# A change to a kernel

A Trainium2 kernel in Tile. Each change is traced through the code before it is run; then its result is given, and at the end why.

## The inputs

From the reference program:

~~~python
D_MODEL = 1024
BATCH = 1
SEQ = 1024
DEPTH = 1
DEC_BATCH = 8
DEC_SEQ = 16
PAST_LEN = 512
CHUNK = 64
LEFT_CHUNKS = 8
BAND = LEFT_CHUNKS * CHUNK
N_HEADS = 16
HEAD_DIM = 64
ATTN_WIDTH = N_HEADS * HEAD_DIM
ATTN_SCALE = HEAD_DIM ** -0.5
MAX_REL = 128
LRU_WIDTH = 1024
LRU_BLOCKS = 16
LRU_BLOCK = LRU_WIDTH // LRU_BLOCKS
CONV_W = 4
LRU_C = 8.0
PEER_HEADS = 8
N_KEYS = 128
N_EXPERTS = N_KEYS * N_KEYS
D_KEY = 256
HALF_KEY = D_KEY // 2
TOPK_HALF = 16
TOPK = 16
TOKEN_BLOCK = 128
EPS = 1e-6
NEG_INF = -1e30
IN_COLS = 3 * ATTN_WIDTH + 2 * LRU_WIDTH + 2 * D_MODEL
SPLITS = (ATTN_WIDTH, 2 * ATTN_WIDTH, 3 * ATTN_WIDTH, 3 * ATTN_WIDTH + LRU_WIDTH,
          3 * ATTN_WIDTH + 2 * LRU_WIDTH, 3 * ATTN_WIDTH + 2 * LRU_WIDTH + D_MODEL)
kernel_name = 'hybrid_stream_band_rglru_peer'
~~~

The reference program's inputs, by name, type and shape:

~~~text
x_prompt: float32 [1, 1024, 1024]
x_sample: float32 [8, 16, 1024]
cache_k: float32 [1, 8, 512, 16, 64]
cache_v: float32 [1, 8, 512, 16, 64]
state_conv: float32 [1, 8, 3, 1024]
state_lru: float32 [1, 8, 1024]
norm_mix: float32 [1, 1024]
w_in: float32 [1, 1024, 7168]
rel_table: float32 [1, 16, 257]
conv_w: float32 [1, 4, 1024]
conv_b: float32 [1, 1024]
lru_wr: float32 [1, 16, 64, 64]
lru_br: float32 [1, 1024]
lru_wi: float32 [1, 16, 64, 64]
lru_bi: float32 [1, 1024]
lru_lambda: float32 [1, 1024]
w_branch_attn: float32 [1, 1024, 1024]
w_branch_lru: float32 [1, 1024, 1024]
w_out: float32 [1, 1024, 1024]
norm_ffn: float32 [1, 1024]
peer_wq: float32 [1, 1024, 2048]
peer_keys1: float32 [1, 8, 128, 128]
peer_keys2: float32 [1, 8, 128, 128]
peer_u: float32 [1, 16384, 1024]
peer_v: float32 [1, 16384, 1024]
norm_final: float32 [1024]
~~~

## The kernel

This version passes the check below.

~~~python
from collections import deque
from contextlib import ExitStack
import numpy as np
import concourse.bass as bass
import concourse.tile as tile
from concourse import mybir
from concourse._compat import with_exitstack
F32 = mybir.dt.float32
U32 = mybir.dt.uint32
I32 = mybir.dt.int32
U16 = mybir.dt.uint16
F32R = mybir.dt.float32r
F16 = mybir.dt.float16
BF16 = mybir.dt.bfloat16
ACTF = mybir.ActivationFunctionType
ALU = mybir.AluOpType
AX = mybir.AxisListType
D = 1024
KT = 8
NPB = 8
SB = 8
NB = 9
TT = NB * 128
NH = 16
EPS = 1e-6
NEG = -1e30
LOW = -3e38
GELU_A = 0.044715
GELU_C = 0.7978845608028654
CQ, CK, CV, CX, CG, CGA, CGR = (8 * i for i in range(7))
GROUPS = ((0, 1), (2, 3, 4, SB), (5, 6, 7))
DENSE = (3, 4, SB, 7)
GATHER = (0, 1, 2, 5, 6)
ROW_BUFS = 6
RAW_BUFS = 4
S_BUFS = (10, 8, 8)
RATE = (0, 0.4, 1.9)
LO_DVE = (1, 3, 3, 3)
ECH = 4
def r32(ap):
    return ap.bitcast(F32R)
@with_exitstack
def kernel_body(ctx, tc, a):
    nc = tc.nc
    V, S, P, T = nc.vector, nc.scalar, nc.gpsimd, nc.tensor
    const = ctx.enter_context(tc.tile_pool(name="const", bufs=1))
    w_p = ctx.enter_context(tc.tile_pool(name="w", bufs=2))
    g_p = ctx.enter_context(tc.tile_pool(name="g", bufs=ROW_BUFS))
    res_p = ctx.enter_context(tc.tile_pool(name="res", bufs=1))
    sel_p = ctx.enter_context(tc.tile_pool(name="sel", bufs=1))
    tk = ctx.enter_context(tc.tile_pool(name="tk", bufs=1))
    sm_p = ctx.enter_context(tc.tile_pool(name="sm", bufs=4))
    dr_p = ctx.enter_context(tc.tile_pool(name="dr", bufs=1, space=bass.MemoryType.DRAM))
    ps_p = ctx.enter_context(tc.tile_pool(name="ps_p", bufs=2, space=bass.MemoryType.PSUM))
    ps_s = ctx.enter_context(tc.tile_pool(name="ps_s", bufs=3, space=bass.MemoryType.PSUM))
    ident = const.tile([128, 128], F32, name="ident")
    nc.sync.dma_start(ident, a["ident"])
    par = const.tile([128, 9, 8], F32, name="par")
    nc.sync.dma_start(par, a["par"])
    (CW0, CW1, CW2, CW3, C_B, B_R, B_I, LAM, GAIN) = range(9)
    far = const.tile([128, 16], F32, name="far")
    nc.sync.dma_start(far, a["far_p"])
    far_s = const.tile([128, 2], F32, name="far_s")
    nc.sync.dma_start(far_s, a["far_s"])
    iota = const.tile([128, 128], F16, name="iota")
    P.iota(iota, pattern=[[1, 128]], base=0, channel_multiplier=0, allow_small_or_imprecise_dtypes=True)
    xr_last = const.tile([128, 8, 3], F32, name="xr_last")
    h_last = const.tile([128, 8], F32, name="h_last")
    V.memset(xr_last, 0.0)
    V.memset(h_last, 0.0)
    st_conv = const.tile([128, 8, 8, 3], F32, name="st_conv")
    nc.sync.dma_start(st_conv, a["st_conv"])
    st_lru = const.tile([128, 8, 8], F32, name="st_lru")
    nc.sync.dma_start(st_lru, a["st_lru"])
    conv_s = const.tile([128, 8, 8, 3], F32, name="conv_s")
    lru_s = const.tile([128, 8, 8], F32, name="lru_s")
    hb = const.tile([128, 2, 8], F32, name="hb")
    V.tensor_scalar(hb, par[:, B_R:B_I + 1, :], 0.5, None, op0=ALU.mult)
    sp = const.tile([128, 8], F32, name="sp")
    t0 = const.tile([128, 8], F32, name="sp0")
    t1 = const.tile([128, 8], F32, name="sp1")
    t2 = const.tile([128, 8], F32, name="sp2")
    lam = par[:, LAM, :]
    V.tensor_scalar(t0, lam, -1.0, None, op0=ALU.mult)
    V.tensor_tensor(t1, lam, t0, op=ALU.min)
    S.activation(t1, t1, ACTF.Exp)
    V.tensor_scalar(t2, t1, 2.0, None, op0=ALU.add)
    V.reciprocal(t2, t2)
    V.tensor_tensor(t1, t1, t2, op=ALU.mult)
    V.tensor_tensor(t2, t1, t1, op=ALU.mult)
    V.memset(sp, 1.0 / 17.0)
    for n in (15, 13, 11, 9, 7, 5, 3, 1):
        V.tensor_tensor(sp, sp, t2, op=ALU.mult)
        V.tensor_scalar(sp, sp, 1.0 / n, None, op0=ALU.add)
    V.scalar_tensor_tensor(sp, t1, 2.0, sp, op0=ALU.mult, op1=ALU.mult)
    V.scalar_tensor_tensor(sp, t0, 0.0, sp, op0=ALU.max, op1=ALU.add)
    sp4 = const.tile([128, 8], F32, name="sp4")
    V.tensor_scalar(sp4, sp, 4.0, None, op0=ALU.mult)
    sp4n = const.tile([128, 8], F32, name="sp4n")
    V.tensor_scalar(sp4n, sp, -4.0, None, op0=ALU.mult)
    xt_d = {b: dr_p.tile([128, D], F32, name=f"xt_d{b}") for b in range(NB)}
    s_d = {b: dr_p.tile([8, 128, 2, 128], F32, name=f"s_d{b}") for b in range(NB)}
    e_d = {b: dr_p.tile([128, 128], I32, name=f"e_d{b}") for b in GATHER}
    g_d = {b: dr_p.tile([128, 128], F32, name=f"g_d{b}") for b in GATHER}
    tab_d = {b: dr_p.tile([128, 4, 128], F32, name=f"tab_d{b}") for b in DENSE}
    x2_d = {b: dr_p.tile([128, D], F32, name=f"x2_d{b}") for b in range(NB)}
    def rstd_of(ss, q_="", r=None):
        m = sm_p.tile([128, 1], F32, name="rs_m" + q_)
        V.tensor_scalar(m, ss, 1.0 / D, EPS, op0=ALU.mult, op1=ALU.add)
        if r is None:
            r = sm_p.tile([128, 1], F32, name="rs_r" + q_)
        S.activation(r, m, ACTF.Sqrt)
        V.reciprocal(r, r)
        q = sm_p.tile([128, 1], F32, name="rs_q" + q_)
        V.tensor_tensor(q, r, r, op=ALU.mult)
        V.tensor_tensor(q, q, m, op=ALU.mult)
        V.tensor_scalar(q, q, -0.5, 1.5, op0=ALU.mult, op1=ALU.add)
        V.tensor_tensor(r, r, q, op=ALU.mult)
        return r
    def ssq(x, junk, q_=""):
        ss = sm_p.tile([128, 1], F32, name="ss" + q_)
        S.activation(junk, x, ACTF.Square, accum_out=ss)
        return ss
    def split(hi, lo, src, eng):
        S.copy(r32(hi), src)
        eng.tensor_tensor(r32(lo), src, hi, op=ALU.subtract)
    nw = [0]
    phase = [0]
    def load_split(src, hi=None, lo=None, shape=(128, KT, 128)):
        raw = w_p.tile(list(shape), F32, name="raw", tag="raw", bufs=RAW_BUFS)
        nc.sync.dma_start(raw, src)
        if hi is None:
            hi = w_p.tile(list(shape), F32, name="hi", tag="hi")
            lo = w_p.tile(list(shape), F32, name="lo", tag="lo")
        nw[0] += 1
        split(hi, lo, raw, V if nw[0] % LO_DVE[phase[0]] == 0 else P)
        return hi, lo
    def mm3(out, l, r, first, last):
        (lh, ll), (rh, rl) = l, r
        T.matmul(out, r32(lh), r32(rh), start=first, stop=False)
        T.matmul(out, r32(lh), r32(rl), start=False, stop=False)
        T.matmul(out, r32(ll), r32(rh), start=False, stop=last)
    def proj(src, x, Tn):
        hi, lo = load_split(src)
        ps = ps_p.tile([128, Tn], F32, name="pp", tag="pp")
        for k in range(KT):
            mm3(ps, (hi[:, k, :], lo[:, k, :]), (x[:, 0, k, 0:Tn], x[:, 1, k, 0:Tn]), k == 0, k == KT - 1)
        return ps
    def transpose_in(x, dst, c0):
        pt = ps_s.tile([128, 8, 128], F32, name="tr", tag="S")
        for k in range(8):
            T.transpose(pt[:, k, :], x[:, k * 128:(k + 1) * 128], ident)
        split(dst[:, 0, :, c0:c0 + 128], dst[:, 1, :, c0:c0 + 128], pt, V)
    fill = deque()
    def tick(n=1):
        for _ in range(n):
            if fill:
                fill.popleft()()
    def mixer(mp, blocks, t0, rate, after):
        nb = len(blocks)
        Tn = nb * 128
        pb = [b for b in blocks if b < NPB]
        Tp = len(pb) * 128
        samp = SB in blocks
        due = [0.0]
        def scr(shape, name, dt=F32):
            return mp["s"].tile(shape, dt, name=name, tag="s")
        def pair(name):
            return mp["big"].tile([128, 2, KT, Tn], F32, name=name, tag="big")
        def pj(src, x):
            ps = proj(src, x, Tn)
            due[0] += rate
            while due[0] >= 1.0:
                due[0] -= 1.0
                tick()
            return ps
        xn = pair("xn")
        gain = w_p.tile([128, D], F32, name="gain", tag="raw", bufs=RAW_BUFS)
        nc.sync.dma_start(gain, a["norm_mix"].to_broadcast([128, D]))
        for i, b in enumerate(blocks):
            x = w_p.tile([128, D], F32, name="x", tag="hi")
            nc.sync.dma_start(x, a["x"][b])
            xs = w_p.tile([128, D], F32, name="xs", tag="lo")
            r = rstd_of(ssq(x, xs))
            V.scalar_tensor_tensor(xs, x, r, gain, op0=ALU.mult, op1=ALU.mult)
            transpose_in(xs, xn, i * 128)
        ol = pair("ol")
        def lru_in(c):
            ps = pj(a["w_in"][CX + c], xn)
            bd = mp["b"].tile([128, 2, 128], F32, name="bd")
            nc.sync.dma_start(bd, a["lru_bd"][c])
            xr = scr([128, 3 + Tn], "xr")
            xc = scr([128, Tn], "xc")
            V.tensor_copy(xr[:, 0:3], xr_last[:, c, :])
            S.copy(xr[:, 3:3 + Tp], ps[:, 0:Tp])
            if samp:
                xq = sm_p.tile([128, 8, 19], F32, name="xq", bufs=1)
                V.tensor_copy(xq[:, :, 0:3], st_conv[:, c])
                S.copy(xq[:, :, 3:19], ps[:, Tp:Tn].rearrange("p (s t) -> p s t", s=8))
            V.tensor_copy(xr_last[:, c, :], xr[:, Tp:Tp + 3])
            V.tensor_scalar(xc[:, 0:Tp], xr[:, 0:Tp], par[:, CW0, c:c + 1], par[:, C_B, c:c + 1],
                            op0=ALU.mult, op1=ALU.add)
            for i in range(1, 4):
                V.scalar_tensor_tensor(xc[:, 0:Tp], xr[:, i:i + Tp], par[:, CW0 + i, c:c + 1], xc[:, 0:Tp],
                                       op0=ALU.mult, op1=ALU.add)
            if samp:
                V.tensor_copy(conv_s[:, c], xq[:, :, 16:19])
                xcs = xc[:, Tp:Tn].rearrange("p (s t) -> p s t", s=8)
                V.tensor_scalar(xcs, xq[:, :, 0:16], par[:, CW0, c:c + 1], par[:, C_B, c:c + 1],
                                op0=ALU.mult, op1=ALU.add)
                for i in range(1, 4):
                    V.scalar_tensor_tensor(xcs, xq[:, :, i:i + 16], par[:, CW0 + i, c:c + 1], xcs,
                                           op0=ALU.mult, op1=ALU.add)
            return bd, xc
        def lru_gelu(c):
            ps = pj(a["w_in"][CG + c], xn)
            gb = mp["b"].tile([128, Tn], F32, name="gb", tag="qs", bufs=1)
            S.copy(gb, ps)
            q = scr([128, Tn], "gq")
            S.activation(q, gb, ACTF.Square)
            V.tensor_scalar(q, q, GELU_A, 1.0, op0=ALU.mult, op1=ALU.add)
            P.tensor_tensor(q, q, gb, op=ALU.mult)
            S.activation(q, q, ACTF.Tanh, scale=GELU_C)
            V.scalar_tensor_tensor(gb, q, 1.0, gb, op0=ALU.add, op1=ALU.mult)
            return gb
        def lru_gates(c, bd, xc, gb):
            pr = ps_p.tile([128, Tn], F32, name="pp", tag="pp")
            T.matmul(pr, bd[:, 0, :], xc, start=True, stop=True)
            tr = scr([128, Tn], "tr")
            S.activation(tr, pr, ACTF.Tanh, scale=0.5, bias=hb[:, 0, c:c + 1])
            pi = ps_p.tile([128, Tn], F32, name="pp", tag="pp")
            T.matmul(pi, bd[:, 1, :], xc, start=True, stop=True)
            ti = scr([128, Tn], "ti")
            S.activation(ti, pi, ACTF.Tanh, scale=0.5, bias=hb[:, 1, c:c + 1])
            av = scr([128, Tn], "av")
            S.activation(av, tr, ACTF.Exp, scale=sp4n[:, c:c + 1], bias=sp4n[:, c:c + 1])
            S.activation(tr, tr, ACTF.Tanh, scale=sp4[:, c:c + 1], bias=sp4[:, c:c + 1])
            V.scalar_tensor_tensor(xc, ti, 1.0, xc, op0=ALU.add, op1=ALU.mult)
            S.activation(ti, av, ACTF.Square)
            V.scalar_tensor_tensor(tr, ti, 1.0, tr, op0=ALU.add, op1=ALU.mult)
            S.activation(tr, tr, ACTF.Sqrt)
            V.scalar_tensor_tensor(xc, xc, 0.5, tr, op0=ALU.mult, op1=ALU.mult)
            h = ti
            V.tensor_tensor_scan(h[:, 0:Tp], av[:, 0:Tp], xc[:, 0:Tp], h_last[:, c:c + 1],
                                 op0=ALU.mult, op1=ALU.add)
            V.tensor_copy(h_last[:, c:c + 1], h[:, Tp - 1:Tp])
            if samp:
                bs = xc[:, Tp:Tn].rearrange("p (s t) -> p s t", s=8)[:, :, 0:1]
                as_ = av[:, Tp:Tn].rearrange("p (s t) -> p s t", s=8)[:, :, 0:1]
                ah = sm_p.tile([128, 8, 1], F32, name="ah")
                V.tensor_tensor(ah, as_, st_lru[:, c].unsqueeze(2), op=ALU.mult)
                V.tensor_tensor(bs, bs, ah, op=ALU.add)
                V.memset(as_, 0.0)
                V.tensor_tensor_scan(h[:, Tp:Tn], av[:, Tp:Tn], xc[:, Tp:Tn], 0.0,
                                     op0=ALU.mult, op1=ALU.add)
                V.tensor_copy(lru_s[:, c].unsqueeze(2),
                              h[:, Tp:Tn].rearrange("p (s t) -> p s t", s=8)[:, :, 15:16])
            V.scalar_tensor_tensor(h, h, 0.5, gb, op0=ALU.mult, op1=ALU.mult)
            split(ol[:, 0, c, :], ol[:, 1, c, :], h, V)
        st = lru_in(0)
        for c in range(KT):
            nxt = lru_in(c + 1) if c + 1 < KT else None
            lru_gates(c, *st, lru_gelu(c))
            st = nxt
        mr_d = dr_p.tile([KT, 128, Tn], F32, name=f"mr_d{blocks[0]}")
        def gate(col):
            pg = pj(a["w_in"][col], xn)
            tg = scr([128, Tn], "tg")
            S.activation(tg, pg, ACTF.Tanh, scale=0.5)
            return tg
        tgs = deque([gate(CGR), gate(CGR + 1)])
        for c in range(KT):
            tg = tgs.popleft()
            pm = pj(a["w_bl"][c], ol)
            V.scalar_tensor_tensor(tg, tg, 1.0, pm, op0=ALU.add, op1=ALU.mult)
            nc.sync.dma_start(mr_d[c], tg)
            if c + 2 < KT:
                tgs.append(gate(CGR + c + 2))
        oa = pair("oa")
        w0 = max(0, blocks[0] - 4)
        nprev = blocks[0] - w0
        q_d = dr_p.tile([8, 128, 128], F32, name="q_d") if samp else None
        def softmax(s, n, bias, near):
            if n > 512:
                sv, sn = s[:, :, 0:320], s[:, 1, 64:320]
            else:
                sv, sn = s[:, 0, 0:n], s[:, 0, n - near:n]
            V.tensor_tensor(sn, sn, bias, op=ALU.add)
            mx = sm_p.tile([128, 1], F32, name="mx")
            V.tensor_reduce(out=mx, in_=sv, axis=AX.XY if n > 512 else AX.X, op=ALU.max, negate=True)
            p = scr([128, n], "p")
            sm = sm_p.tile([128, 1], F32, name="sum")
            S.activation(p.rearrange("p (a c) -> p a c", a=2) if n > 512 else p, sv, ACTF.Exp, bias=mx,
                         accum_out=sm)
            V.reciprocal(sm, sm)
            S.activation(p, p, ACTF.Copy, scale=sm)
            return p
        def turn(s, p, n):
            pT = scr([128, n // 128, 128], "pT")
            nk = n // 128
            for m in range(2 if nk > 4 else 1):
                n0, n1 = 4 * m, min(4 * m + 4, nk)
                for k in range(n0, n1):
                    T.transpose(s[:, m, (k - n0) * 128:(k - n0 + 1) * 128], p[:, k * 128:(k + 1) * 128], ident)
                S.copy(pT[:, n0:n1, :].rearrange("p k q -> p (k q)"), s[:, m, 0:(n1 - n0) * 128])
            return pT
        def qkv(hp, st):
            c0 = nprev * 128
            def q_():
                pq = pj(a["w_in"][CQ + hp], xn)
                st["q"] = qT = scr([128, Tn], "qT")
                S.activation(qT, pq, ACTF.Copy, scale=0.125)
                if samp:
                    nc.scalar.dma_start(q_d[hp], qT[:, Tp:Tn])
                st["b"] = bias = mp["b"].tile([128, 2, 256], F32, name="bias")
                nc.sync.dma_start(bias, a["bias_p"][2 * hp:2 * hp + 2].rearrange("h p c -> p h c"))
                for e in range(2):
                    V.tensor_scalar(bias[:, e, :], bias[:, e, :], far[:, 2 * hp + e:2 * hp + e + 1], None,
                                    op0=ALU.subtract)
            def store(dst, src, order):
                for i, b in enumerate(blocks):
                    if i == 0 or b != blocks[i - 1] + 1:
                        n = 1
                        while i + n < nb and blocks[i + n] == b + n:
                            n += 1
                        nc.scalar.dma_start(dst(b, n).rearrange(order), src[:, nprev + i:nprev + i + n, :])
            def k_():
                st["k"] = kT = mp["kv"].tile([128, nprev + nb, 128], F32, name="kT")
                if nprev:
                    nc.sync.dma_start(kT[:, 0:nprev, :],
                                      a["k_all"][w0:w0 + nprev, hp].rearrange("b c t -> c b t"))
                pk = pj(a["w_in"][CK + hp], xn)
                S.copy(kT.rearrange("p b t -> p (b t)")[:, c0:c0 + Tn], pk)
                store(lambda b, n: a["k_all"][b:b + n, hp], kT, "b c t -> c b t")
            def v_():
                st["v"] = vv = mp["kv"].tile([128, nprev + nb, 128], F32, name="vv")
                if nprev:
                    nc.sync.dma_start(vv[:, 0:nprev, :],
                                      a["v_all"][w0:w0 + nprev, :, hp, :].rearrange("b t c -> t b c"))
                pv = pj(a["w_in"][CV + hp], xn)
                vT = scr([128, Tn], "vT")
                S.copy(vT, pv)
                pt = ps_p.tile([128, 4, 128], F32, name="tr", tag="pp")
                for i in range(nb):
                    T.transpose(pt[:, i, :], vT[:, i * 128:(i + 1) * 128], ident)
                S.copy(vv[:, nprev:nprev + nb, :], pt[:, 0:nb, :])
                store(lambda b, n: a["v_all"][b:b + n, :, hp, :], vv, "b t c -> t b c")
            return [q_, k_, v_]
        po_of = {}
        def prompt_unit(hp, st, i, b, e):
            kb0 = max(0, b - 4)
            nk = b - kb0 + 1
            n = nk * 128
            ko = (kb0 - w0) * 128
            r0 = 64 * e
            near = min(256, n)
            def first():
                s = ps_s.tile([128, 2, 512], F32, name="S", tag="S")
                nh = 320 if n > 512 else n
                kf = st["k"].rearrange("p b t -> p (b t)")
                for m in range(n // nh):
                    T.matmul(s[:, m, 0:nh], st["q"][r0:r0 + 64, i * 128:(i + 1) * 128],
                             kf[r0:r0 + 64, ko + m * nh:ko + (m + 1) * nh], start=True, stop=True)
                if b >= 4:
                    V.memset(s[64:128, 0, 0:64], NEG)
                return s, softmax(s, n, st["b"][:, e, 256 - near:256], near)
            def second(pT):
                if e == 0:
                    po_of[hp, i] = ps_p.tile([128, 128], F32, name="pp", tag="pp")
                po = po_of[hp, i]
                for k in range(nk):
                    T.matmul(po[r0:r0 + 64, :], st["v"][:, kb0 - w0 + k, r0:r0 + 64], pT[:, k, :],
                             start=(k == 0), stop=(k == nk - 1))
                if e == 1:
                    c1 = slice(i * 128, (i + 1) * 128)
                    split(oa[:, 0, hp, c1], oa[:, 1, hp, c1], po, V)
            return first, lambda s, p: turn(s, p, n), second
        held = {}
        def sample_unit(hg, sq):
            def load():
                if sq == 0:
                    held["k"] = mp["b"].tile([128, 4, 128], F32, name="kns", tag="kns", bufs=1)
                    nc.sync.dma_start(held["k"], a["k_all"][SB, hg * 4:hg * 4 + 4].rearrange("h c t -> c h t"))
                    held["v"] = mp["b"].tile([128, 4, 128], F32, name="vns", tag="vns", bufs=1)
                    nc.sync.dma_start(held["v"], a["v_all"][SB, :, hg * 4:hg * 4 + 4, :])
                    held["q"] = mp["b"].tile([128, 4, 128], F32, name="qs", tag="qs", bufs=1)
                    nc.sync.dma_start(held["q"], q_d[hg * 4:hg * 4 + 4].rearrange("h c t -> c h t"))
                    held["b"] = mp["b"].tile([128, 128], F32, name="bs1", tag="bs1", bufs=1)
                    nc.sync.dma_start(held["b"], a["bias_s1"][hg])
            def first():
                load()
                vns["v"] = held["v"]
                qbd = mp["b"].tile([128, 4, 32], F32, name="qbd")
                P.memset(qbd, 0.0)
                for e in range(2):
                    r0 = slice(64 * e, 64 * e + 64)
                    P.tensor_copy(qbd[r0, :, 16 * e:16 * e + 16], held["q"][r0, :, 16 * sq:16 * sq + 16])
                bs = mp["b"].tile([128, 256], F32, name="bs")
                nc.sync.dma_start(bs[:, 128:256], a["bias_s2"][hg, sq])
                P.tensor_copy(bs[:, 0:128], held["b"])
                V.tensor_scalar(bs, bs, far_s[:, hg:hg + 1], None, op0=ALU.subtract)
                s = ps_s.tile([128, 2, 512], F32, name="S", tag="S")
                for i in range(4):
                    r = slice(32 * i, 32 * i + 32)
                    ck = mp["c"].tile([128, 512], F32, name="ck", tag="c")
                    nc.sync.dma_start(ck, a["cache_k"][sq, hg * 4 + i])
                    for out, kk in ((s[r, 0, 0:320], ck[:, 0:320]), (s[r, 1, 0:192], ck[:, 320:512]),
                                    (s[r, 1, 192:320], held["k"][:, i, :])):
                        T.matmul(out, qbd[:, i, :], kk, start=True, stop=True, tile_position=(0, 32 * i))
                return s, softmax(s, 640, bs, 256)
            vns = {}
            def second(pT):
                po = ps_p.tile([128, 128], F32, name="pp", tag="pp")
                for i in range(4):
                    cv = mp["c"].tile([128, 4, 128], F32, name="cv", tag="c")
                    nc.sync.dma_start(cv, a["cache_v"][sq, hg * 4 + i])
                    for k in range(5):
                        T.matmul(po[32 * i:32 * i + 32, :], pT[:, k, 32 * i:32 * i + 32],
                                 cv[:, k, :] if k < 4 else vns["v"][:, i, :], start=(k == 0), stop=(k == 4),
                                 tile_position=(0, 32 * i))
                ob = scr([128, 128], "ob")
                S.copy(ob, po)
                pt = ps_p.tile([128, 4, 2, 16], F32, name="tr", tag="pp")
                T.transpose(pt.rearrange("p i e q -> p (i e q)"), ob, ident)
                for e in range(2):
                    r0 = slice(64 * e, 64 * e + 64)
                    c1 = slice(Tp + 16 * sq, Tp + 16 * sq + 16)
                    split(oa[r0, 0, hg * 4:hg * 4 + 4, c1], oa[r0, 1, hg * 4:hg * 4 + 4, c1],
                          pt[r0, :, e, :], V)
            return first, lambda s, p: turn(s, p, 640), second
        late = deque()
        def step(unit, between=()):
            old = late.popleft() if len(late) > 1 or unit is None else None
            if old:
                pT = old[0][1](*old[1])
            if unit:
                late.append((unit, unit[0]()))
            for f in between:
                f()
            if old:
                old[0][2](pT)
        tg_d = dr_p.tile([KT, 128, Tn], F32, name=f"tg_d{blocks[0]}")
        def gate_a(c):
            def go():
                nc.sync.dma_start(tg_d[c], gate(CGA + c))
            return go
        st = {}
        for f in qkv(0, st):
            f()
        for hp in range(8):
            units = [prompt_unit(hp, st, i, b, e) for i, b in enumerate(pb) for e in range(2)]
            if samp and hp >= 4:
                units += [sample_unit(0, 2 * (hp - 4)), sample_unit(0, 2 * (hp - 4) + 1)]
            st = {}
            more = deque(qkv(hp + 1, st) if hp < 7 else [gate_a(c) for c in range(2 if samp else KT)])
            n = len(more)
            for i, u in enumerate(units):
                k = (n * (i + 1)) // len(units) - (n * i) // len(units)
                step(u, [more.popleft() for _ in range(k)])
        if samp:
            for sq in range(8):
                step(sample_unit(1, sq), [gate_a(sq)] if sq >= 2 else ())
        while late:
            step(None)
        mg = pair("mg")
        for c in range(KT):
            tg = scr([128, Tn], "tg")
            nc.sync.dma_start(tg, tg_d[c])
            mr = scr([128, Tn], "mr")
            nc.sync.dma_start(mr, mr_d[c])
            pm = pj(a["w_ba"][c], oa)
            V.scalar_tensor_tensor(tg, tg, 1.0, pm, op0=ALU.add, op1=ALU.mult)
            P.tensor_tensor(tg, mr, tg, op=ALU.add)
            split(mg[:, 0, c, :], mg[:, 1, c, :], tg, V)
        xt2 = pair("xt2")
        x2T = []
        for c in range(KT):
            pm = pj(a["w_o"][c], mg)
            x2c = (mp["c"].tile([128, Tn], F32, name="x2c", tag="c") if c < 4 else
                   mp["kv"].tile([128, Tn], F32, name="x2c", tag=("kT", "vv")[c % 2]))
            x2T.append(x2c)
            xT = scr([128, Tn], "xT")
            nc.sync.dma_start(xT, a["xT"][c, :, t0:t0 + Tn])
            V.scalar_tensor_tensor(x2c, pm, 0.5, xT, op0=ALU.mult, op1=ALU.add)
            gc = par[:, GAIN, c:c + 1]
            S.activation(r32(xt2[:, 0, c, :]), x2c, ACTF.Copy, scale=gc)
            V.scalar_tensor_tensor(r32(xt2[:, 1, c, :]), x2c, gc, xt2[:, 0, c, :], op0=ALU.mult, op1=ALU.subtract)
        rs = []
        def tokens(i):
            b = blocks[i]
            pt = ps_s.tile([128, 8, 128], F32, name="tr", tag="S")
            for k in range(8):
                T.transpose(pt[:, k, :], x2T[k][:, i * 128:(i + 1) * 128], ident)
            hs = []
            ss = sm_p.tile([128, 2], F32, name="ss2")
            for m in range(2):
                x2 = scr([128, 512], "x2")
                S.copy(x2, pt[:, 4 * m:4 * m + 4, :].rearrange("p k t -> p (k t)"))
                nc.scalar.dma_start(x2_d[b][:, m * 512:m * 512 + 512], x2)
                sq = scr([128, 512], "sq")
                S.activation(sq, x2, ACTF.Square, accum_out=ss[:, m:m + 1])
                hs.append((x2, sq))
            V.tensor_tensor(ss[:, 0:1], ss[:, 0:1], ss[:, 1:2], op=ALU.add)
            r = mp["b"].tile([128, 1], F32, name=f"r{i}", bufs=1)
            rstd_of(ss[:, 0:1], "", r)
            rs.append(r)
            for m, (x2, xt) in enumerate(hs):
                V.scalar_tensor_tensor(xt, x2, r, gain[:, m * 512:m * 512 + 512], op0=ALU.mult, op1=ALU.mult)
                nc.scalar.dma_start(xt_d[b][:, m * 512:m * 512 + 512], xt)
        def wq(h):
            keys = mp["b"].tile([128, 2, 128], F32, name="keys", tag="bd")
            nc.sync.dma_start(keys, a["keysT"][h])
            qs = []
            for hf in range(2):
                pq = pj(a["wq"][2 * h + hf], xt2)
                q = scr([128, Tn], "pq")
                S.copy(q, pq)
                qs.append(q)
            return keys, qs
        def scores(h, keys, qs):
            for i, b in enumerate(blocks):
                if i % 2 == 0:
                    so = mp["b"].tile([128, 2, 2, 128], F32, name="so", tag=("kns", "vns")[i // 2], bufs=1)
                sc = ps_p.tile([128, 2, 128], F32, name="pp", tag="pp")
                for hf in range(2):
                    T.matmul(sc[:, hf, :], qs[hf][:, i * 128:(i + 1) * 128], keys[:, hf, :], start=True, stop=True)
                S.activation(so[:, i % 2], sc, ACTF.Copy, scale=rs[i])
                nc.scalar.dma_start(s_d[b][h], so[:, i % 2])
        gain = w_p.tile([128, D], F32, name="gain", tag="raw", bufs=RAW_BUFS)
        nc.sync.dma_start(gain, a["norm_ffn"].to_broadcast([128, D]))
        prev = wq(0)
        for i in range(nb):
            tokens(i)
        for h in range(8):
            nxt = wq(h + 1) if h < 7 else None
            scores(h, *prev)
            if h in after:
                after[h]()
            prev = nxt
    def select(b):
        st = {}
        def head(h):
            def go():
                if h == 0:
                    st["v"] = tk.tile([128, 2, 8, 16], F32, name="val")
                    st["i"] = tk.tile([128, 2, 8, 16], U16, name="idx")
                sc = tk.tile([128, 2, 128], F32, name="sc", bufs=2)
                nc.sync.dma_start(sc, s_d[b][h])
                for hf in range(2):
                    v, ix = st["v"][:, hf], st["i"][:, hf]
                    V.max(v[:, h, 0:8], sc[:, hf, :])
                    V.max_index(ix[:, h, 0:8], v[:, h, 0:8], sc[:, hf, :])
                    V.match_replace(sc[:, hf, :], v[:, h, 0:8], sc[:, hf, :], LOW)
                    V.max(v[:, h, 8:16], sc[:, hf, :])
                    V.max_index(ix[:, h, 8:16], v[:, h, 8:16], sc[:, hf, :])
            return go
        def candidates():
            v1, v2 = st["v"][:, 0], st["v"][:, 1]
            st["c"] = cand = tk.tile([128, 8, 64], F32, name="cand")
            for dst, a0, na, nbb in ((0, 0, 1, 16), (16, 1, 3, 8), (40, 4, 4, 4), (56, 8, 8, 1)):
                V.tensor_tensor(
                    cand[:, :, dst:dst + na * nbb].rearrange("p h (a b) -> p h a b", a=na),
                    v1[:, :, a0:a0 + na].unsqueeze(3).to_broadcast([128, 8, na, nbb]),
                    v2[:, :, 0:nbb].unsqueeze(2).to_broadcast([128, 8, na, nbb]), op=ALU.add)
            st["ts"] = tk.tile([128, 8, 16], F32, name="ts")
            st["tp"] = tk.tile([128, 8, 16], U32, name="tp")
        def pick(h0):
            def go():
                ts, tp, cand = st["ts"], st["tp"], st["c"]
                for h in range(h0, h0 + 4):
                    V.max(ts[:, h, 0:8], cand[:, h, :])
                    V.max_index(tp[:, h, 0:8], ts[:, h, 0:8], cand[:, h, :])
                    V.match_replace(cand[:, h, :], ts[:, h, 0:8], cand[:, h, :], LOW)
                    V.max(ts[:, h, 8:16], cand[:, h, :])
                    V.max_index(tp[:, h, 8:16], ts[:, h, 8:16], cand[:, h, :])
            return go
        def ranks():
            tpf = st["tp"].rearrange("p h k -> p (h k)")
            pf = tk.tile([128, 128], F32, name="pf")
            V.tensor_copy(pf, tpf)
            m1 = tk.tile([128, 128], F32, name="m1")
            m2 = tk.tile([128, 128], F32, name="m2")
            m3 = tk.tile([128, 128], F32, name="m3")
            V.tensor_scalar(m1, pf, 16.0, None, op0=ALU.is_ge)
            V.tensor_scalar(m2, pf, 40.0, None, op0=ALU.is_ge)
            V.tensor_scalar(m3, pf, 56.0, None, op0=ALU.is_ge)
            st["ra"] = ra = tk.tile([128, 128], F32, name="ra")
            st["rb"] = rb = tk.tile([128, 128], F32, name="rb", tag="pf")
            sh = tk.tile([128, 128], U32, name="sh")
            tf = tk.tile([128, 128], F32, name="tf")
            def comb(out, c0, c1, c2, c3):
                V.tensor_scalar(tf, m1, float(c1), float(c0), op0=ALU.mult, op1=ALU.add)
                V.scalar_tensor_tensor(tf, m2, float(c2), tf, op0=ALU.mult, op1=ALU.add)
                V.scalar_tensor_tensor(out, m3, float(c3), tf, op0=ALU.mult, op1=ALU.add)
            comb(sh, 15, -8, -4, -3)
            V.tensor_tensor(sh, tpf, sh, op=ALU.bitwise_and)
            V.tensor_copy(rb, sh)
            comb(sh, 4, -1, -1, -2)
            V.tensor_tensor(sh, tpf, sh, op=ALU.logical_shift_right)
            comb(ra, 0, -1, -5, -42)
            V.tensor_tensor(ra, ra, sh, op=ALU.add)
        def lookup(hf):
            def go():
                rk = st["ra"] if hf == 0 else st["rb"]
                xf = tk.tile([128, 8, 16], F32, name=f"xf{hf}", tag=f"m{1 + 2 * hf}")
                V.tensor_copy(xf, st["i"][:, hf])
                st["e", hf] = res = tk.tile([128, 8, 16], F32, name=f"i{hf}", tag=("m2", "tf")[hf])
                for q in range(2):
                    oh = tk.tile([128, 4, 16, 16], BF16, name="oh", tag="cand")
                    V.tensor_tensor(oh.rearrange("p h k r -> p (h k) r"),
                                    rk[:, 64 * q:64 * q + 64].unsqueeze(2).to_broadcast([128, 64, 16]),
                                    iota[:, 0:16].unsqueeze(1).to_broadcast([128, 64, 16]), op=ALU.is_equal)
                    V.tensor_tensor(oh, oh, xf[:, 4 * q:4 * q + 4].unsqueeze(2).to_broadcast([128, 4, 16, 16]),
                                    op=ALU.mult)
                    V.tensor_reduce(out=res[:, 4 * q:4 * q + 4, :], in_=oh, axis=AX.X, op=ALU.add)
            return go
        def weights():
            ts = st["ts"]
            ii = [st["e", hf].rearrange("p h k -> p (h k)") for hf in range(2)]
            g = tk.tile([128, 8, 16], F32, name="gd", tag="pf")
            V.tensor_tensor(g, ts, ts[:, :, 0:1].to_broadcast([128, 8, 16]), op=ALU.subtract)
            S.activation(g, g, ACTF.Exp)
            sm = tk.tile([128, 8], F32, name="gs")
            V.tensor_reduce(out=sm, in_=g, axis=AX.X, op=ALU.add)
            V.reciprocal(sm, sm)
            V.tensor_tensor(g, g, sm.unsqueeze(2).to_broadcast([128, 8, 16]), op=ALU.mult)
            gf = g.rearrange("p h k -> p (h k)")
            if b in DENSE:
                fill.insert(0 if b == DENSE[3] else min(3, len(fill)), lambda: tables(ii, gf))
            else:
                ei = tk.tile([128, 128], I32, name="ei", tag="ra")
                V.scalar_tensor_tensor(ei, ii[0], 128.0, ii[1], op0=ALU.mult, op1=ALU.add)
                nc.sync.dma_start(e_d[b], ei)
                nc.sync.dma_start(g_d[b], gf)
        def tables(ii, gf):
            pt = ps_p.tile([128, 4, 128], F32, name="tr", tag="pp")
            for n, src in enumerate((ii[0], ii[1], gf)):
                T.transpose(pt[:, n, :], src, ident)
            tab = tk.tile([128, 4, 128], F32, name="tab", tag="cand")
            S.copy(tab[:, 0:2, :], pt[:, 0:2, :])
            gh = tk.tile([128, 128], F16, name="gh")
            S.activation(gh, pt[:, 2, :], ACTF.Copy, scale=16384.0)
            V.tensor_copy(tab[:, 2, :], gh)
            V.scalar_tensor_tensor(tab[:, 3, :], pt[:, 2, :], 16384.0, tab[:, 2, :],
                                   op0=ALU.mult, op1=ALU.subtract)
            rc = tk.tile([128, 128], F32, name="rc", tag="m1")
            V.tensor_scalar(rc, tab[:, 2, :], 1e-30, None, op0=ALU.max)
            V.reciprocal(rc, rc)
            V.tensor_tensor(tab[:, 3, :], tab[:, 3, :], rc, op=ALU.mult)
            nc.sync.dma_start(tab_d[b], tab)
        return ([head(h) for h in range(8)] + [candidates, pick(0), pick(4), ranks, lookup(0), lookup(1), weights])
    def finish(b, x2, tmp, q_=""):
        r = rstd_of(ssq(x2, tmp, q_), q_)
        nc.sync.dma_start(tmp, a["norm_final"].to_broadcast([128, D]))
        V.scalar_tensor_tensor(x2, x2, r, tmp, op0=ALU.mult, op1=ALU.mult)
        nc.sync.dma_start(a["y"][b], x2)
    def gather_rows(table, ei, j):
        t = g_p.tile([128, D], F32, name="row", tag="g")
        P.indirect_dma_start(out=t, out_offset=None, in_=table,
                             in_offset=bass.IndirectOffsetOnAxis(ap=ei[:, j:j + 1], axis=0))
        return t
    def gather(b):
        ei = sel_p.tile([128, 128], I32, name="ei")
        nc.sync.dma_start(ei, e_d[b])
        hh = sel_p.tile([128, 128], F32, name="hh")
        xt = res_p.tile([128, D], F32, name="xt")
        nc.sync.dma_start(xt, xt_d[b])
        for j in range(128):
            u = gather_rows(a["peer_u"], ei, j)
            V.scalar_tensor_tensor(u, u, 1.0, xt, op0=ALU.mult, op1=ALU.mult, accum_out=hh[:, j:j + 1])
        g = sel_p.tile([128, 128], F32, name="gw")
        nc.sync.dma_start(g, g_d[b])
        x2 = res_p.tile([128, D], F32, name="x2")
        nc.sync.dma_start(x2, x2_d[b])
        q = sel_p.tile([128, 128], F32, name="q")
        if b in GROUPS[2]:
            S.activation(q, hh, ACTF.Gelu_apprx_tanh)
            V.tensor_tensor(q, q, g, op=ALU.mult)
        else:
            V.tensor_tensor(q, hh, hh, op=ALU.mult)
            V.tensor_scalar(q, q, GELU_A, 1.0, op0=ALU.mult, op1=ALU.add)
            V.tensor_tensor(q, q, hh, op=ALU.mult)
            S.activation(q, q, ACTF.Tanh, scale=GELU_C)
            V.scalar_tensor_tensor(q, q, 1.0, hh, op0=ALU.add, op1=ALU.mult)
            V.scalar_tensor_tensor(q, q, 0.5, g, op0=ALU.mult, op1=ALU.mult)
        for j in range(128):
            v = gather_rows(peer_v, ei, j)
            V.scalar_tensor_tensor(x2, v, q[:, j:j + 1], x2, op0=ALU.mult, op1=ALU.add)
        tmp = g_p.tile([128, D], F32, name="yf", tag="g")
        finish(b, x2, tmp, "g")
    peer_v = a["peer_v"].rearrange("e p d -> (e p) d")
    NCH = 4 * len(DENSE)
    G_d = dr_p.tile([NCH, 128, 128, 32], F32, name="G_d")
    def build_g(gp, b):
        n0 = 4 * DENSE.index(b)
        st = {}
        def part(c, t4):
            def go():
                if c == 0 and t4 == 0:
                    st["t"] = gp["st"].tile([128, 4, 128], F32, name="tab")
                    nc.sync.dma_start(st["t"], tab_d[b])
                if t4 == 0:
                    st["s"] = gp["st"].tile([128, 128, 32], F32, name="st")
                tab, sg = st["t"], st["s"]
                oh = gp["oh"].tile([128, 4, 3, 128], F16, name="oh1")
                for j in range(4):
                    t = c * 32 + t4 * 4 + j
                    P.tensor_scalar(oh[:, j, 0, :], iota, tab[:, 1, t:t + 1], None, op0=ALU.is_equal)
                    V.tensor_scalar(oh[:, j, 1, :], iota, tab[:, 0, t:t + 1], tab[:, 2, t:t + 1],
                                    op0=ALU.is_equal, op1=ALU.mult)
                    S.activation(oh[:, j, 2, :], oh[:, j, 1, :], ACTF.Copy, scale=tab[:, 3, t:t + 1])
                later.append(lambda: products(c, t4, oh, sg))
                if len(later) > 1:
                    later.popleft()()
            return go
        def products(c, t4, oh, sg):
            pg = ps_p.tile([128, 4, 128], F32, name="pg", tag="pp")
            for j in range(4):
                for n in range(2):
                    T.matmul(pg[:, j, :], oh[:, j, 0, :], oh[:, j, 1 + n, :], start=(n == 0), stop=(n == 1))
            S.activation(sg[:, :, t4 * 4:t4 * 4 + 4].rearrange("p i t -> p t i"), pg, ACTF.Copy,
                         scale=2.0 ** -14)
            if t4 == 7:
                nc.sync.dma_start(G_d[n0 + c], sg)
        later = deque()
        return [part(c, t4) for c in range(4) for t4 in range(8)] + [lambda: later.popleft()()]
    def dense(dp):
        nd = len(DENSE)
        Td = nd * 128
        xt2 = dp["x"].tile([128, 2, KT, Td], F32, name="xd")
        accs = []
        for i, b in enumerate(DENSE):
            x = w_p.tile([128, D], F32, name="xt", tag="lo")
            nc.sync.dma_start(x, xt_d[b])
            transpose_in(x, xt2, i * 128)
            acc = dp["x"].tile([128, D], F32, name=f"acc{i}")
            nc.sync.dma_start(acc, x2_d[b])
            accs.append(acc)
        def u_phase(e, gt):
            tick(2)
            ps = ps_p.tile([128, Td], F32, name="pp", tag="pp")
            hi, lo = load_split(a["peer_ut"][e])
            for k in range(KT):
                mm3(ps, (hi[:, k, :], lo[:, k, :]), (xt2[:, 0, k, :], xt2[:, 1, k, :]), k == 0, k == KT - 1)
            wh = dp["w"].tile([128, Td], F32, name="wh")
            wl = dp["w"].tile([128, Td], F32, name="wl")
            w = dp["w"].tile([128, Td], F32, name="wf", bufs=1)
            S.activation(w, ps, ACTF.Gelu_apprx_tanh)
            w3 = w.rearrange("p (c t) -> p c t", t=32)
            V.tensor_tensor(w3, w3, gt[:, :, e % ECH, :], op=ALU.mult)
            split(wh, wl, w, V)
            return wh, wl
        def load_v(e):
            vh = dp["v"].tile([128, D], F32, name="vh")
            vl = dp["v"].tile([128, D], F32, name="vl")
            return load_split(a["peer_v"][e], vh, vl, (128, D))
        def load_g(c):
            gt = dp["g"].tile([128, NCH, ECH, 32], F32, name="gt")
            nc.sync.dma_start(gt, G_d[:, :, c * ECH:(c + 1) * ECH, :].rearrange("n p i t -> p n i t"))
            return gt
        kept = [ps_s.tile([128, 2, 512], F32, name="S", tag="S") for _ in range(2)]
        def v_phase(c, ws, vs):
            for i in (2, 0, 3, 1):
                held = i < len(kept)
                po = kept[i] if held else ps_s.tile([128, 2, 512], F32, name="S", tag="S")
                c1 = slice(i * 128, i * 128 + 128)
                for n, ((wh, wl), (vh, vl)) in enumerate(zip(ws, vs)):
                    for q, (l, r) in enumerate(((wh, vh), (wh, vl), (wl, vh))):
                        for m in range(2):
                            T.matmul(po[:, m, :], r32(l[:, c1]), r32(r[:, m * 512:m * 512 + 512]),
                                     start=(n == 0 and q == 0 and (c == 0 or not held)),
                                     stop=(n == ECH - 1 and q == 2 and (c == nch - 1 or not held)))
                if not held or c == nch - 1:
                    V.tensor_tensor(accs[i], accs[i], po.rearrange("p m c -> p (m c)"), op=ALU.add)
        nch = 128 // ECH
        gt = load_g(0)
        ws, vs = [u_phase(0, gt)], [load_v(0)]
        for c in range(nch):
            for e in range(c * ECH + 1, (c + 1) * ECH):
                ws.append(u_phase(e, gt))
                vs.append(load_v(e))
            nxt = []
            if c + 1 < nch:
                gt = load_g(c + 1)
                nxt = [u_phase((c + 1) * ECH, gt)]
            v_phase(c, ws, vs)
            ws = nxt
            vs = [load_v((c + 1) * ECH)] if nxt else []
        for i, b in enumerate(DENSE):
            out = w_p.tile([128, D], F32, name="yo", tag="hi")
            finish(b, accs[i], out)
    es_g = ExitStack()
    gp = {}
    for n, blocks in enumerate(GROUPS):
        phase[0] = n
        if n == 2:
            gp["st"] = es_g.enter_context(tc.tile_pool(name="st", bufs=1, side="right", reuse_waits="tile"))
            gp["oh"] = es_g.enter_context(tc.tile_pool(name="oh", bufs=2, side="right", reuse_waits="tile"))
            for b in DENSE[0:3]:
                fill.extend(build_g(gp, b))
        with ExitStack() as es:
            mp = {}
            for nm, bufs in (("big", 2), ("s", S_BUFS[n]), ("kv", 2), ("b", 2), ("c", 5 if SB in blocks else 4)):
                mp[nm] = es.enter_context(tc.tile_pool(name=f"{nm}{n}", bufs=bufs, reuse_waits="tile"))
            late = select(DENSE[3]) if n == 2 else []
            mixer(mp, blocks, sum(len(g) for g in GROUPS[:n]) * 128, RATE[n], dict(enumerate(late[:8])))
        if late:
            fill.extendleft(late[:7:-1])
            fill.extend(build_g(gp, DENSE[3]))
        tick(10 ** 6)
        for b in blocks:
            if b != DENSE[3]:
                fill.extend(select(b))
    es_g.close()
    with ExitStack() as es:
        dp = {nm: es.enter_context(tc.tile_pool(name=f"d{nm}", bufs=bufs, reuse_waits="tile"))
              for nm, bufs in (("x", 1), ("w", ECH + 1), ("v", ECH), ("g", 2))}
        phase[0] = 3
        dense(dp)
    for b in GATHER:
        gather(b)
    nc.sync.dma_start(a["conv_p"], xr_last)
    nc.sync.dma_start(a["lru_p"], h_last)
    nc.sync.dma_start(a["conv_s"], conv_s)
    nc.sync.dma_start(a["lru_s"], lru_s)
def layout(inp):
    f = np.float32
    inp = {k: np.asarray(v) for k, v in inp.items()}
    def wt(w):
        n = w.shape[1] // 128
        return np.ascontiguousarray(w.reshape(8, 128, n, 128).transpose(2, 1, 0, 3))
    def pc(v):
        return v.reshape(8, 128).T
    d = {}
    d["x"] = np.concatenate([inp["x_prompt"].reshape(8, 128, D), inp["x_sample"].reshape(1, 128, D)])
    order = [b for g in GROUPS for b in g]
    d["xT"] = np.ascontiguousarray(d["x"][order].reshape(TT, 8, 128).transpose(1, 2, 0))
    d["ident"] = np.eye(128, dtype=f)
    cw = inp["conv_w"][0]
    d["par"] = np.ascontiguousarray(np.stack(
        [pc(cw[i]) for i in range(4)]
        + [pc(inp["conv_b"][0]), pc(inp["lru_br"][0]), pc(inp["lru_bi"][0]), pc(inp["lru_lambda"][0]),
           pc(inp["norm_ffn"].reshape(D))], axis=1))
    d["norm_mix"] = inp["norm_mix"].reshape(1, D)
    tab = inp["rel_table"][0]
    d["far_p"] = np.ascontiguousarray(np.broadcast_to(tab[:, 256], (128, 16)))
    i = np.arange(128)[:, None]
    j = np.arange(256)[None, :]
    bias = tab[:, np.clip(i + 128 - j, -128, 128) + 128]
    bias[:, 0:64, 192:256] = NEG
    d["bias_p"] = np.ascontiguousarray(bias)
    rows = np.arange(128)
    hl, qi = rows // 16, rows % 16
    heads = np.stack([hg * 8 + hl for hg in range(2)])
    d["far_s"] = np.ascontiguousarray(tab[heads, 256].T)
    kpos = 384 + np.arange(128)
    ix = np.clip(512 + qi[:, None] - kpos[None, :], -128, 128) + 128
    d["bias_s1"] = np.ascontiguousarray(tab[heads[:, :, None], ix[None]])
    b2 = np.full((2, 8, 128, 128), NEG, f)
    ix2 = qi[:, None] - np.arange(16)[None, :] + 128
    new = tab[heads[:, :, None], ix2[None]]
    for s in range(8):
        b2[:, s, :, 16 * s:16 * s + 16] = new
    d["bias_s2"] = b2
    d["norm_ffn"] = inp["norm_ffn"].reshape(1, D)
    d["norm_final"] = inp["norm_final"].reshape(1, D)
    sc = inp["state_conv"][0]
    d["st_conv"] = np.ascontiguousarray(sc.reshape(8, 3, 8, 128).transpose(3, 2, 0, 1))
    d["st_lru"] = np.ascontiguousarray(inp["state_lru"][0].reshape(8, 8, 128).transpose(2, 1, 0))
    d["w_in"] = wt(inp["w_in"][0])
    d["w_ba"] = wt(inp["w_branch_attn"][0])
    d["w_bl"] = wt(inp["w_branch_lru"][0])
    d["w_o"] = wt(inp["w_out"][0])
    d["wq"] = wt(inp["peer_wq"][0])
    bd = np.zeros((8, 128, 2, 128), f)
    for n, w in enumerate((inp["lru_wr"][0], inp["lru_wi"][0])):
        for c in range(8):
            for e in range(2):
                bd[c, 64 * e:64 * e + 64, n, 64 * e:64 * e + 64] = w[2 * c + e]
    d["lru_bd"] = bd
    d["keysT"] = np.ascontiguousarray(
        np.stack([inp["peer_keys1"][0], inp["peer_keys2"][0]], axis=1).transpose(0, 3, 1, 2))
    ck = inp["cache_k"][0]
    d["cache_k"] = np.ascontiguousarray(ck.reshape(8, 512, 8, 128).transpose(0, 2, 3, 1))
    d["cache_v"] = np.ascontiguousarray(
        inp["cache_v"][0].reshape(8, 4, 128, 8, 128).transpose(0, 3, 2, 1, 4))
    d["peer_u"] = inp["peer_u"][0]
    d["peer_ut"] = np.ascontiguousarray(inp["peer_u"][0].reshape(128, 128, 8, 128).transpose(0, 3, 2, 1))
    d["peer_v"] = inp["peer_v"][0].reshape(128, 128, D)
    return d
_OUTS = {
    "y": (NB, 128, D), "k_all": (NB, 8, 128, 128), "v_all": (NB, 128, 8, 128),
    "conv_p": (128, 8, 3), "lru_p": (128, 8), "conv_s": (128, 8, 8, 3), "lru_s": (128, 8, 8),
}
def kernel(**inputs):
    import concourse.bacc as bacc
    from concourse.bass_utils import run_bass_kernel_spmd
    arrays = layout(inputs)
    nc = bacc.Bacc("TRN2", target_bir_lowering=False, num_devices=1)
    aps = {k: nc.dram_tensor(k, v.shape, mybir.dt.from_np(v.dtype), kind="ExternalInput").ap()
           for k, v in arrays.items()}
    for k, s in _OUTS.items():
        aps[k] = nc.dram_tensor(k, s, F32, kind="ExternalOutput").ap()
    with tile.TileContext(nc) as tc:
        kernel_body(tc, aps)
    o = run_bass_kernel_spmd(nc, [arrays], core_ids=[0]).results[0]
    y = np.asarray(o["y"])
    k = np.asarray(o["k_all"]).transpose(0, 3, 1, 2).reshape(TT, D)
    v = np.asarray(o["v_all"]).reshape(TT, D)
    c = np.ascontiguousarray
    def rows(m, lo, hi, shape):
        return c(m[lo:hi]).reshape(shape)
    return (
        c(y[:8]).reshape(1, 1024, D), c(y[8]).reshape(8, 16, D),
        rows(k, 512, 1024, (1, 1, 512, 16, 64)), rows(v, 512, 1024, (1, 1, 512, 16, 64)),
        c(np.asarray(o["conv_p"]).transpose(2, 1, 0)).reshape(1, 1, 3, D),
        c(np.asarray(o["lru_p"]).T).reshape(1, 1, D),
        rows(k, 1024, 1152, (1, 8, 16, 16, 64)), rows(v, 1024, 1152, (1, 8, 16, 16, 64)),
        c(np.asarray(o["conv_s"]).transpose(2, 3, 1, 0)).reshape(1, 8, 3, D),
        c(np.asarray(o["lru_s"]).transpose(2, 1, 0)).reshape(1, 8, D),
    )
~~~

## The check

Each version is built for the chip and then run in the instruction-level simulator with its race detector on. The run must end, and the outputs must be finite and agree with the reference within bounds. A version can fail by a data race, a semaphore race, a deadlock, NaN or inf, wrong values, a read of memory that it has not written, or a refusal by the build. The simulator fills memory that was never written with NaN and refuses most reads of bytes that still belong to an earlier tile. Tile gives a tile its slot at its first write; tiles of one tag take their slots in the order in which the code first writes them, while other ready work may be reordered; a deadlock over slots is found when the kernel is built.

## Change 1, to the kernel above

~~~diff
--- before.py
+++ after.py
@@ -28,13 +28,13 @@
 GELU_A = 0.044715
 GELU_C = 0.7978845608028654
 CQ, CK, CV, CX, CG, CGA, CGR = (8 * i for i in range(7))
-GROUPS = ((0, 1), (2, 3, 4, SB), (5, 6, 7))
-DENSE = (3, 4, SB, 7)
+GROUPS = ((0, 1, SB), (2, 3, 4), (5, 6, 7))
+DENSE = (SB, 3, 4, 7)
 GATHER = (0, 1, 2, 5, 6)
 ROW_BUFS = 6
 RAW_BUFS = 4
-S_BUFS = (10, 8, 8)
-RATE = (0, 0.4, 1.9)
+S_BUFS = (9, 8, 8)
+RATE = (0, 1.0, 1.4)
 LO_DVE = (1, 3, 3, 3)
 ECH = 4
 def r32(ap):
@@ -791,25 +791,29 @@
             finish(b, accs[i], out)
     es_g = ExitStack()
     gp = {}
+    late = []
     for n, blocks in enumerate(GROUPS):
         phase[0] = n
-        if n == 2:
-            gp["st"] = es_g.enter_context(tc.tile_pool(name="st", bufs=1, side="right", reuse_waits="tile"))
-            gp["oh"] = es_g.enter_context(tc.tile_pool(name="oh", bufs=2, side="right", reuse_waits="tile"))
-            for b in DENSE[0:3]:
-                fill.extend(build_g(gp, b))
+        if n:
+            if not gp:
+                gp["st"] = es_g.enter_context(tc.tile_pool(name="st", bufs=1, side="right", reuse_waits="tile"))
+                gp["oh"] = es_g.enter_context(tc.tile_pool(name="oh", bufs=2, side="right", reuse_waits="tile"))
+            for b in GROUPS[n - 1]:
+                if b in DENSE:
+                    fill.extend(build_g(gp, b))
         with ExitStack() as es:
             mp = {}
             for nm, bufs in (("big", 2), ("s", S_BUFS[n]), ("kv", 2), ("b", 2), ("c", 5 if SB in blocks else 4)):
                 mp[nm] = es.enter_context(tc.tile_pool(name=f"{nm}{n}", bufs=bufs, reuse_waits="tile"))
-            late = select(DENSE[3]) if n == 2 else []
+            if n == 2 and DENSE[3] in blocks:
+                late = select(DENSE[3])
             mixer(mp, blocks, sum(len(g) for g in GROUPS[:n]) * 128, RATE[n], dict(enumerate(late[:8])))
         if late:
             fill.extendleft(late[:7:-1])
             fill.extend(build_g(gp, DENSE[3]))
         tick(10 ** 6)
         for b in blocks:
-            if b != DENSE[3]:
+            if b in GATHER or not late:
                 fill.extend(select(b))
     es_g.close()
     with ExitStack() as es:
~~~

### Trace

1. The diff in order.
   - `GROUPS` moves SB from group 1 to group 0: Tn becomes 384, 384, 384.
   - `DENSE` is reordered to `(SB, 3, 4, 7)`, which sets the indices into `G_d`, `accs` and `xd`.
   - `S_BUFS[0]` goes from 10 to 9. `RATE` becomes `(0, 1.0, 1.4)`.
   - `late = []` is hoisted. The `st` and `oh` pools are opened at n=1, and `build_g` is queued for the previous group's dense blocks.
   - `late` is set only at n=2. The final select filter becomes `b in GATHER or not late`.

2. Group 0 as a sampled group.
   - blocks = (0, 1, 8), pb = [0, 1], Tp = 256, nprev = 0.
   - In `store`, i=0 gives b=0, and n grows to 2 because `blocks[1] == 1`; `blocks[2] == 8` is not 2, so it stops. i=1 is skipped. At i=2, 8 != 2, so a run of one starts. All three blocks are written once.
   - `xr_last` takes columns Tp:Tp+3 of `xr`, whose width is 3+384. Columns 256..258 are the last three of prompt block 1, because `xr[:, 3:3 + Tp]` was filled. That is right.
   - The scan carries `h_last` from column 255, and the sample part starts at 256 from its own state.

3. Do the sample units read `k_all[SB]` and `q_d` after they are written? Unit (0, 0) comes at hp=4 and reads pairs 0..3, which `qkv(0..3)` stored earlier in the code. The hg=1 units come after the hp loop, when pairs 4..7 are stored. `q_d` is created because samp is true in group 0. At hp=7, `more` holds gate_a(0), gate_a(1), and the rest come with sq = 2..7, so `tg_d` is complete. Closed by `for sq in range(8): step(sample_unit(1, sq), ...)`.

4. Groups 1 and 2 reading earlier keys. Group 1 has w0 = 0 and nprev = 2, and reads blocks 0..1 written in group 0. Group 2 has w0 = 1 and nprev = 4, and reads blocks 1..4 from groups 0 and 1. Block 4 has nk = 5, n = 640, and `kT` holds five blocks. The indices hold.

5. Space. Group 1 now has Tn = 384 with 8 `s` slots and 4 `c` slots, plus `st` and `oh`. Group 2 has the same widths with nprev = 4 instead of 2, so its `kv` tiles are larger, and it carried the same side pools before. Group 0 with 384 columns has `big` at 2 × 24576 bytes, against 2 × 32768 in the former sampled group, and one more `s` slot. Neither total exceeds one that already fitted.

6. The `late` logic. At n=0 and n=1 `late` is empty, so every block is selected: 0, 1, SB, then 2, 3, 4. At n=2 `late` holds the 15 items of select(7); 5 and 6 are in `GATHER`, and 7 is not. `late[:7:-1]` with extendleft puts items 8..14 in front in order. Every block is selected exactly once.

7. Now the order inside `fill`. After group 0's mixer, `tick(10 ** 6)` finds it empty. Then `fill.extend(select(b))` runs for b = 0, 1, SB: 15 items each, 45 in all, with SB's `weights` as item 44. At n=1 the loop over `GROUPS[0]` adds `build_g(gp, SB)`: 32 parts and one closing lambda, items 45..77. So `build_g(SB)` directly follows `select(SB)`.

8. Where does the writer of `tab_d[SB]` go? The only one is `tables`, ending in `nc.sync.dma_start(tab_d[b], tab)`. It is not in the list from `select`; it is queued when `weights` runs: `fill.insert(0 if b == DENSE[3] else min(3, len(fill)), lambda: tables(ii, gf))`. For b = SB, `DENSE[3]` is 7, so the position is min(3, len(fill)). At that moment `fill` has 33 entries, all of `build_g(SB)`. The position is 3, and the queue becomes part(0,0), part(0,1), part(0,2), tables, part(0,3), and so on.

9. What does part(0,0) do? With c == 0 and t4 == 0 it runs `nc.sync.dma_start(st["t"], tab_d[b])`. The next pop after `weights` is this one, so the load of `tab_d[SB]` is emitted before any instruction that writes `tab_d[SB]`. Dependencies are recorded from the accesses in code order, so the load has no producer; the later store can only be ordered after it. `tab_d` is a DRAM pool tile with no initial data. The loaded `tab` then feeds part(0,0), (0,1) and (0,2) as `tab[:, 1, t:t + 1]`, and stays in `st["t"]` for all 32 parts, because it is not reloaded.

10. Could the rate change the order? Ticks only pop from the left. Whether they come from `pj` at 1.0 per call or from the final `tick(10 ** 6)`, the sequence is the same. During group 1 there are over 100 `pj` calls for 79 items, so all of it happens inside the mixer. Nothing else inserts into `fill` between `weights` and part(0,0).

11. Is the earlier arrangement different here? Before the change, the last select was SB and the following build was that of block 3, whose table had been queued during select(4). The three jumped parts belonged to block 3, and SB's build came 66 items later. The distance of three was therefore harmless there.

12. Group 2's queue under the new order: select(2), select(3), select(4), build_g(3), build_g(4). tables(3) lands inside select(4). tables(4) lands after three parts of build_g(3), long before build_g(4). Block 7 uses position 0, before its build. Only SB is hit.

13. Other uses of `DENSE` order. `n0 = 4 * DENSE.index(b)` in `build_g` and `enumerate(DENSE)` in `dense` use the same tuple, and `finish(b, accs[i], out)` writes y by b. The host's xT order follows `GROUPS`, and t0 sums group lengths: 0, 384, 768. These agree.

14. Weighing. The one fault found is certain on every schedule: block SB's table tile is read before its first write. It would meet the check as a read of never-written memory when the simulator reads the bytes. NaN further on, through `G_d`, would only be its consequence. The forecast is a failure by reading unwritten memory at the load of `tab_d[SB]` in part(0,0).

Verdict before the run: it reads memory that it has not written, or goes out of bounds (chance of passing: 3 in 100).

### Result

The version produced NaN or inf.

~~~text
NonfiniteError: tab_d8_168 has 65536 nan elements, 100%
~~~

## Trying a fix

Steps 8 and 9 found this fault. `tab_d8_168` is `tab_d[SB]`, with `SB = 8`; its 128 × 4 × 128 words are the 65536 NaN elements, 100% because no store preceded the load. The repair must put SB's `tables` at position 0.

~~~diff
--- before.py
+++ after.py
@@ -627,5 +627,5 @@
             gf = g.rearrange("p h k -> p (h k)")
             if b in DENSE:
-                fill.insert(0 if b == DENSE[3] else min(3, len(fill)), lambda: tables(ii, gf))
+                fill.insert(0 if b in (SB, DENSE[3]) else min(3, len(fill)), lambda: tables(ii, gf))
             else:
                 ei = tk.tile([128, 128], I32, name="ei", tag="ra")
~~~

At position 0, SB's `tables` is popped before part(0,0), so the store to `tab_d[SB]` precedes its load in code order and the load waits for it. Blocks 3 and 4 still get their tables before their builds. No tile or byte is added, and block 7 already uses this position. The remaining risk is a value or ordering fault in the regrouping that the NaN hid; the traced indices make that unlikely. Chance of passing: 88 in 100.

The patched version passed the check.

The run confirms the order: with `tables` at position 0, the store of SB's table precedes its load and the NaN is gone; the patched version was not run on a chip. The patch cures the fault and gives up only the three-item delay for SB. "must put SB's `tables` at position 0" is too strong: by the code, queueing another block's selection after SB's would also work. `min(3, len(fill))` still rests on queue order for blocks 3 and 4.

## Why change 1 failed

A deferred writer must be popped before the first part that reads its tile; the rule comes from the code, since dependencies follow code order. Before the change, the build queued right after `select(SB)` was block 3's, which protected the offset of three.

A chip would be harmed too (not run): the load precedes the store in program order, so SB's expert weights would be built from whatever that DRAM held.

The trace in hindsight. Steps 8 and 9 decided it. Step 14 expected the check to report the unwritten read and held that NaN further on, through `G_d`, "would only be its consequence"; the message reports the NaN content of the `tab_d8` tile itself, so it confirms the tile and the cause.

Step 10 is false in "over 100 `pj` calls": group 1 makes 8+8 in the LRU input and gelu, 8+8 for `CGR` gates and `w_bl`, 24 for q, k, v, 8 for `CGA`, 8+8 for `w_ba` and `w_o`, 16 for `wq`, which is 96. With 79 items to pop, its conclusion stands. Step 11 is wrong on when block 3's table was queued: `weights` queued it at the end of `select(3)`, and it was popped inside `select(4)`. The conclusion of step 11 stands too.

The patched version keeps the new groups, slots and select filter and passes, which supports steps 2 to 6 in the simulator.

To carry over. When blocks are regrouped or a work queue is reordered, replay the queue around every item that inserts another item at a fixed offset, and check that the inserted writer is still popped before the first reader of its tile.
